# A change to a kernel

A Trainium2 kernel in raw Bass. Each change is traced through the code before it is run; then its result is given, and at the end why.

## The inputs

From the reference program:

~~~python
D_MODEL = 1024
BATCH = 1
SEQ = 1024
DEPTH = 1
CHUNK = 64
N_MEM = 256
EPS = 1e-6
GLA_HEADS = 4
GLA_DK = 64
GLA_DV = 128
GLA_WIDTH = GLA_HEADS * GLA_DV
GLA_KW = GLA_HEADS * GLA_DK
GATE_RANK = 16
GATE_TAU = 16.0
SG_WIDTH = D_MODEL - GLA_WIDTH
SG_GROUPS = 4
SG_GROUP_CH = SG_WIDTH // SG_GROUPS
SG_BLOCK = 128
X_HEADS = 4
X_HEAD_DIM = D_MODEL // X_HEADS
D_FF = -(-8 * D_MODEL // (3 * 256)) * 256
OFF_Q = 0
OFF_K = OFF_Q + GLA_KW
OFF_V = OFF_K + GLA_KW
OFF_G = OFF_V + GLA_WIDTH
OFF_A = OFF_G + GLA_WIDTH
OFF_U = OFF_A + GATE_RANK
OFF_SV = OFF_U + SG_WIDTH
D_IN = OFF_SV + SG_WIDTH
kernel_name = "hybrid_gla_gmlp_memxattn_sandwich"
_drawn_inputs = setup_inputs
def setup_inputs(seed: int = 0) -> dict:
    key = jax.random.key(seed)
    ks = jax.random.split(key, 24)
    L = DEPTH
    def w(k, shape, fan_in):
        return jax.random.normal(k, shape, jnp.float32) * (fan_in ** -0.5)
    def gain(k, shape):
        return 1.0 + 0.02 * jax.random.normal(k, shape, jnp.float32)
    def small(k, shape):
        return 0.02 * jax.random.normal(k, shape, jnp.float32)
    return {
        "x": jax.random.normal(ks[0], (BATCH, SEQ, D_MODEL), jnp.float32),
        "mem": jax.random.normal(ks[1], (BATCH, N_MEM, D_MODEL), jnp.float32),
        "norm_mix_pre": gain(ks[2], (L, D_MODEL)),
        "w_in": w(ks[3], (L, D_MODEL, D_IN), D_MODEL),
        "w_gate_up": w(ks[4], (L, GATE_RANK, GLA_KW), GATE_RANK),
        "b_gate": 0.5 + 0.1 * jax.random.normal(ks[5], (L, GLA_KW), jnp.float32),
        "gla_onorm": gain(ks[6], (L, GLA_WIDTH)),
        "sg_ln_g": gain(ks[7], (L, SG_WIDTH)),
        "sg_ln_b": small(ks[8], (L, SG_WIDTH)),
        "w_spatial": 0.5 * w(ks[9], (L, SG_GROUPS, SG_BLOCK, SG_BLOCK), SG_BLOCK),
        "b_spatial": gain(ks[10], (L, SG_GROUPS, SG_BLOCK)),
        "w_out": w(ks[11], (L, GLA_WIDTH + SG_WIDTH, D_MODEL), GLA_WIDTH + SG_WIDTH),
        "norm_mix_post": gain(ks[12], (L, D_MODEL)),
        "norm_x_pre": gain(ks[13], (L, D_MODEL)),
        "norm_mem": gain(ks[14], (L, D_MODEL)),
        "w_xq": w(ks[15], (L, D_MODEL, D_MODEL), D_MODEL),
        "w_xkv": w(ks[16], (L, D_MODEL, 2 * D_MODEL), D_MODEL),
        "w_xo": w(ks[17], (L, D_MODEL, D_MODEL), D_MODEL),
        "norm_x_post": gain(ks[18], (L, D_MODEL)),
        "norm_ffn_pre": gain(ks[19], (L, D_MODEL)),
        "w_ffn_gu": w(ks[20], (L, D_MODEL, 2 * D_FF), D_MODEL),
        "w_ffn_down": w(ks[21], (L, D_FF, D_MODEL), D_FF),
        "norm_ffn_post": gain(ks[22], (L, D_MODEL)),
    }
def setup_inputs(seed=0):
    import zlib
    import numpy as np
    out = dict(_drawn_inputs(seed))
    spreads = {}
    factors = {'gla_onorm': 5.458,
     'sg_ln_g': 8.0,
     'sg_ln_b': 8.0,
     'b_spatial': 5.197,
     'norm_mix_post': 3.613,
     'norm_x_pre': 4.205,
     'norm_mem': 2.992,
     'norm_x_post': 13.821,
     'norm_ffn_pre': 11.247,
     'norm_ffn_post': 22.961}
    for name, (base, spread) in spreads.items():
        noise = np.random.default_rng([zlib.crc32(name.encode()), seed]).standard_normal(out[name].shape)
        drawn = base * np.exp(spread * noise) if base else spread * noise
        out[name] = __import__('jax').numpy.asarray(drawn.astype(out[name].dtype))
    for name, factor in factors.items():
        out[name] = (out[name] * factor).astype(out[name].dtype)
    return out
~~~

## The kernel

This version passes the check below. Parts that the changes do not touch are left out, as marked.

~~~python
from contextlib import ExitStack
import concourse.bass as bass
from concourse import mybir
F32 = mybir.dt.float32
F32R = mybir.dt.float32r
ACT = mybir.ActivationFunctionType
ALU = mybir.AluOpType
AX = mybir.AxisListType
P = 128
EPS = 1e-6
CHUNK = 64
HEADS = 4
DK, DV = 64, 128
RANK = 16
GATE_TAU = 16.0
# ... lines 16 to 18 left out
def build(nc, x, x_t, mem, mem_t, w_in, w_a, w_gate_up, b_gate, sg_ln_g, sg_ln_b,
          w_spatial, w_out, norm_mix_post, w_xq, w_xkv,
          w_xo, norm_x_post, norm_ffn_pre, w_ffn_gu, w_ffn_down, norm_ffn_post, out):
    _, T, D = x.shape
    NM = mem.shape[1]
    KT, TT, MT = D // P, T // P, NM // P
    CW = 512
    GW = HEADS * DV
    KW = HEADS * DK
# ... lines 28 to 40 left out
    t_dram = [{name: nc.dram_tensor(f"block_{st}_{name}", [2, P, 2 * CW], F32, kind="Internal").ap()
# ... lines 42 to 86 left out
    STEPS = []
# ... lines 88 to 154 left out
        at = {("xq", 1): [("xq", 0, j) for j in (0, 2, 4, 6)],
              ("xv", 0): [("xq", 1, j) for j in (1, 2, 4, 5)]}.get((name, b))
# ... lines 157 to 186 left out
    with ctx:
        base = (nc.sbuf_base + 63) // 64 * 64
        K = 1024
        at = {}
# ... lines 191 to 197 left out
        def place(name, shape, dt, offset):
            return nc.alloc_sbuf_tensor_at(name, shape, dt, offset=offset)
        def little(name, shape, dt=F32):
            size = 4
            for s in shape[1:]:
                size *= s
            o = small[0]
            small[0] += (size + 31) // 32 * 32
            assert small[0] <= nc.sbuf_usable_end, small[0] - nc.sbuf_usable_end
            return place(name, shape, dt, o)
# ... lines 208 to 212 left out
        raw_act = place("raw_act", [P, KT, T], F32, at["act_hi"])
        memT_raw = place("memT_raw", [P, KT, NM], F32, at["act_hi"])
        xT_raw = place("xT_raw", [P, KT, T], F32, at["act_lo"])
# ... lines 216 to 220 left out
        wo_raw = place("wo_raw", [P, KT, CW], F32, at["w_lo"] + 16 * K)
        b_at = [(at["raw"], at["raw"] + 4 * K), (at["raw"] + 8 * K, at["gain"]),
                (at["w_lo"], at["w_lo"] + 4 * K), (at["w_lo"] + 8 * K, at["w_lo"] + 12 * K)]
# ... lines 224 to 226 left out
        s_at = {"s1": at["w_lo"] + 16 * K, "s2": at["w_hi"] + 16 * K, "s3": at["w_hi"]}
        s_hi = {n: place(n + "_hi", [P, 4, CW], F32R, o)[:, :, :] for n, o in s_at.items()}
        s_lo = {n: place(n + "_lo", [P, 4, CW], F32R, o + 8 * K)[:, :, :] for n, o in s_at.items()}
        s_raw = {n: place(n + "_raw", [P, 4, CW], F32, o + 8 * K)[:, :, :] for n, o in s_at.items()}
# ... lines 231 to 234 left out
        kv_lo = place("kv_lo", [P, 2 * KT, NM], F32R, at["resid"] + 16 * K)
        half = place("half", [P, TT, CW], F32, at["half"])
        memT_hi = place("memT_hi", [P, KT, NM], F32R, at["half"])
        memT_lo = place("memT_lo", [P, KT, NM], F32R, at["half"] + 8 * K)
# ... lines 239 to 251 stand in the diff
        ident = little("ident", [P, P])
# ... lines 253 to 258 stand in the diff
        NVEC = sum(w for _, w in VECTORS)
        mem_first = place("mem_first", [P, NVEC + 4 * NM], F32, at["columns"])
        columns = mem_first[:, 0:NVEC]
        assert 4 * NVEC == at["act_hi"] - at["columns"]
# ... lines 263 to 270 left out
        mhalf = little("mhalf", [P, 4])
        ss = little("ss", [P, 2, 4])
        ssh = little("ssh", [P, TT])
        var = little("var", [P, 4])
        rstd = little("rstd", [P, 4, 4])
        mem_rstd, x_rstd, x_eps = little("mem_rstd", [P, MT]), little("x_rstd", [P, TT]), little("x_eps", [P, TT])
        bn = little("bn", [P, 6])
        mv = little("mv", [P, 2, 2])
        top = little("top", [P, 2, 2])
        den = little("den", [P, 2, 2])
        wraw = [[place("wraw0", [P, 2, CW], F32, at["raw"]), place("wraw1", [P, 2, CW], F32, at["raw"] + 4 * K)],
                [place("wraw2", [P, 2, CW], F32, at["resid"] + 16 * K), place("wraw3", [P, 2, CW], F32, at["tok"])]]
        gain_pre = place("gain_pre", [P, D], F32, at["raw"] + 8 * K)
        t2 = [place(f"t2_{i}", [P, CW], F32, at["gain"] + 2 * i * K) for i in range(2)]
# ... lines 285 to 355 left out
        def z_psum(t):
            return ps[:, (Z, O)[t % 2], 0:KW]
# ... lines 358 to 366 left out
        def sem(name):
            return ctx.enter_context(nc.semaphore(name))
        raw_landed = [sem(f"raw_landed{i}") for i in range(NRAW_DEEP)]
        gu_landed = [raw_landed[2 * i:2 * i + 2] for i in range(3)]
        small_landed, part_landed = sem("small_landed"), sem("part_landed")
# ... lines 372 to 375 left out
        consts = sem("consts")
# ... lines 377 to 381 left out
        ws_landed, ws_ready = sem("ws_landed"), sem("ws_ready")
        hi_split, lo_split = sem("hi_split"), sem("lo_split")
        squared, rstd_ready, xh_ready = sem("squared"), sem("rstd_ready"), sem("xh_ready")
        tr_done, tr_hi, tr_lo, tr_lower = sem("tr_done"), sem("tr_hi"), sem("tr_lo"), sem("tr_lower")
# ... lines 386 to 391 stand in the diff
        u_done, state_ready, o_done, gla_ready = (sem("u_done"), sem("state_ready"), sem("o_done"),
                                                  sem("gla_ready"))
        bn_ready, ln_ready, sg_done, mix_ready = sem("bn_ready"), sem("ln_ready"), sem("sg_done"), sem("mix_ready")
        b_landed, b_hi_done, b_lo_done = [sem(f"b_landed{i}") for i in range(4)], sem("b_hi_done"), sem("b_lo_done")
# ... lines 396 to 437 left out
        def bank(n, w=CW):
            return ps[:, n % MM_BANKS, 0:w]
# ... lines 440 to 498 left out
        def _(sp):
# ... lines 500 to 522 left out
            def block_in(q):
# ... lines 524 to 528 left out
                if name in ("p1", "p2", "p3"):
                    src = w_in[v + {"p1": 0, "p2": 2, "p3": 6}[name] + h]
                else:
                    t = {"p6": "t2", "p5": "t1", "p7": "t3", "p4": "t4"}[name]
                    sp.wait_ge(t_summed, 128 * st + {"t1": 48, "t2": 80, "t3": 96, "t4": 128}[t])
                    src = t_dram[st][t][h]
# ... lines 535 to 674 left out
        def _(pool):
            own = [0]
            def link(ins):
                own[0] += 1
                ins.then_inc(pool_own, 1)
                pool.wait_ge(pool_own, own[0])
# ... lines 681 to 684 left out
            pool.memset(wg[:, :], 0.0).then_inc(pool_own, 1)
            own[0] = 5
            pool.wait_ge(pool_own, 5)
            pool.affine_select(out=ident[:, :], in_=ident[:, :], compare_op=ALU.not_equal, fill=1.0,
                               base=0, pattern=[[-1, P]], channel_multiplier=1).then_inc(consts, 1)
            link(pool.affine_select(out=later[:, :], in_=later[:, :], compare_op=ALU.is_gt, fill=0.0,
                                    base=0, pattern=[[-1, P]], channel_multiplier=1))
            pool.memset(later[CHUNK:P, 0:CHUNK], 0.0).then_inc(consts, 1)
            pool.memset(inchunk[0:CHUNK, 0:1], 1.0).then_inc(consts, 1)
            pool.memset(inchunk[CHUNK:P, 1:2], 1.0).then_inc(consts, 1)
            pool.wait_ge(consts, 4)
            def rstd_of(job):
# ... lines 697 to 701 left out
                else:
                    pool.wait_ge(squared, squares(job))
                    s = squares(job) - 1
                    if kind == "gla":
                        n = 4
                        link(pool.tensor_scalar(var[:, 0:4], ss[:, s % 2, 0:4], x_eps[:, t:t + 1], None, ALU.add))
                    else:
# ... lines 709 to 713 left out
                        link(pool.tensor_scalar(var[:, 0:1], ss[:, s % 2, 0:1], other, EPS,
# ... lines 715 to 719 left out
                elif kind == "x":
                    dst = x_rstd[:, t:t + 1]
                    link(pool.tensor_scalar(x_eps[:, t:t + 1], var[:, 0:1], EPS, None, ALU.mult))
# ... lines 723 to 725 left out
            def store(n):
# ... lines 727 to 729 left out
                    pool.wait_ge(free_act, free_count(SNO["xo", b, r], "act"))
                else:
                    pool.wait_ge(free_dve, free_count(SNO["xq", b, r], "dve"))
                pool.dma_start((o_dram if o else s_dram)[4 * b + r // 2][:, r % 2 * CW:(r % 2 + 1) * CW],
# ... lines 734 to 740 stand in the diff
                return ap.rearrange("j p n -> p j n")
            def block_sum(st, r):
                t, v = t_dram[st], (4, 12)[st]
                b11, b21, b12, b22 = (w_in[v + o:v + o + 2] for o in (0, 2, 4, 6))
                dst, src, add = (("t1", b11, False), ("t3", b22, False), ("t1", b12, True), ("t2", t["t1"], False),
# ... lines 746 to 748 left out
                if add:
                    pool.dma_start(rows(t[dst]), rows(src), accum_op=ALU.add).then_inc(t_summed, 16)
                else:
                    pool.dma_start(rows(t[dst]), rows(src)).then_inc(t_summed, 16)
            for n in range(len(STEPS)):
                if n == X_SUMMED:
                    for no in range(9):
# ... lines 756 to 762 stand in the diff
                for t in X_SQUARE.get(n, ()):
                    rstd_of(("x", t))
                if n in at_step:
                    store(at_step[n])
            pool.wait_ge(squared, squares(("x", 7)))
            pool.memset(state[:, 1, 1, :, :], 0.0).then_inc(consts, 1)
            pool.wait_ge(consts, 7)
# ... lines 770 to 777 left out
            pool.tensor_tensor(out=s_raw["s3"], in0=s_raw["s3"], in1=s_tmp["s3"],
                               op=ALU.subtract).then_inc(s3_made, 1)
# ... lines 780 to 794 left out
            for i in range(FT):
# ... lines 796 to 818 left out
                pool.tensor_tensor(out=s2b, in0=p5, in1=r11, op=ALU.subtract).then_inc(pool_sums, 1)
# ... lines 820 to 822 left out
                pool.tensor_tensor(out=s4b, in0=u2, in1=s2b, op=ALU.subtract).then_inc(pool_sums, 1)
# ... lines 824 to 833 left out
        def _(act):
            own = [0]
            def link(ins):
                own[0] += 1
                ins.then_inc(act_own, 1)
                act.wait_ge(act_own, own[0])
# ... lines 840 to 856 left out
            def in_square(g):
# ... lines 858 to 860 left out
                if kind == "mem" or t + 2 < TT:
                    u = t if kind == "mem" else t + 2
                    act.dma_start(tok[:, t % 2, :], xd[u]).then_inc(tok_landed[t % 2], 16)
            def tr_evac(g):
# ... lines 865 to 869 left out
                if g[0] == "xn3":
# ... lines 871 to 874 left out
                    if t < 4:
                        act.wait_ge(x_back[t], 32)
                        halves = ps[:, b0:b0 + 2, :].rearrange("p b (k n) -> p k b n", k=KT)
                        nc.scalar.activation(resid[:, t, :].rearrange("p (k b n) -> p k b n", k=KT, b=2), halves,
                                             ACT.Copy).then_inc(x_raw, 1)
                        nc.scalar.activation(act_hi[:, :, cols].rearrange("p k (b n) -> p k b n", b=2), halves,
                                             ACT.Copy).then_inc(tr_hi, 2)
                    else:
                        act.wait_ge(x_back[t], 32)
                        nc.scalar.activation(resid[:, t, 0:CW].rearrange("p (a n) -> p a n", a=4), both[:, 0:4, :],
                                             ACT.Copy).then_inc(tr_hi, 1)
# ... lines 886 to 888 left out
                        nc.scalar.activation(act_hi[:, 4:8, cols], both[:, 4:8, :], ACT.Copy).then_inc(tr_hi, 1)
                    return
                for b in range(2):
                    nc.scalar.activation(tr_target(g, b, True), tr_bank(g, b), ACT.Copy).then_inc(tr_hi, 1)
# ... lines 893 to 896 left out
            def gate(t):
                act.wait_ge(z_read, t + 1)
                zt = resid[:, t, 0:KW]
# ... lines 900 to 902 left out
            def evac(n):
                kind, b, t = STEPS[n]
                if kind in ("xk", "xv"):
                    act.wait_ge(mm_done, n + 1)
                    f = 4 * b + t + (KT if kind == "xv" else 0)
                    nc.scalar.activation(kv_hi[:, f, :], bank(n, NM), ACT.Copy).then_inc(kv_hi_done, 1)
                elif kind == "xo":
# ... lines 910 to 915 left out
                    nc.scalar.activation(stage_of(m), bank(n), ACT.Copy,
                                         scale=mem_rstd[:, t % MT:t % MT + 1]).then_inc(free_act, 1)
                elif kind == "k":
                    act.wait_ge(mm_done, n + 1)
                    if t == 0:
                        act.wait_ge(consts, 6)
# ... lines 922 to 929 stand in the diff
                        gate(t - 2)
                elif kind in ("vg", "su"):
                    block_evac(n, int(kind == "su"), BLOCKS[b], t)
                elif kind in ("wo", "o"):
                    act.wait_ge(mm_done, n + 1)
                    if b == 0:
                        act.wait_ge(xx_act, 24)
                        m = y_first(kind, t)
                        nc.scalar.activation(JUNK, bank(n), ACT.Square, scale=D ** -0.5,
                                             accum_out=ssh[:, t:t + 1]).then_inc(y_squared, 1)
                        act.wait_ge(y_squared, m)
                    else:
                        square((kind + "_y", t), [bank(n)])
                elif kind == "s":
                    act.wait_ge(top_ready, 8 * b + t + 1)
                    dst = half[:, t, :] if b == 0 else tok[:, t % 2, 0:CW]
                    if b == 1 and t >= 2:
                        act.wait_ge(tr_done, TRNO["probs", t - 2] + 1)
                    for h in range(2):
                        ins = nc.scalar.activation(dst[:, h * NM:(h + 1) * NM], bank(n)[:, h * NM:(h + 1) * NM],
                                                   ACT.Exp, bias=top[:, t % 2, h:h + 1], scale=XD ** -0.5,
# ... lines 951 to 955 left out
            def block_evac(n, st, name, i):
                lo, up = x_rstd[:, i:i + 1], x_rstd[:, 4 + i:5 + i]
# ... lines 958 to 961 left out
                if name == "p1":
# ... lines 963 to 967 left out
                    nc.scalar.activation(half[:, i, :], ps[:, i, :], ACT.Copy, scale=lo).then_inc(xx_act, 1)
                    if st == 0 and i < 2:
                        gate(TT - 2 + i)
                elif name == "p6":
                    act.wait_ge(gla_ready if st else kdec_ready, i + 1)
                    nc.scalar.activation(resid[:, i, cs], ps[:, i, :], ACT.Copy, scale=lo).then_inc(xx_act, 1)
                elif name == "p5":
                    act.wait_ge(gla_ready if st else kdec_ready, 5 + i)
                    nc.scalar.activation(resid[:, 4 + i, cs], rolling(i), ACT.Copy, scale=up).then_inc(rl_act, 1)
                else:
                    if st:
                        act.wait_ge(u_done, 5 + i)
                    nc.scalar.activation(half[:, 4 + i, :], ps[:, i, :], ACT.Gelu_apprx_tanh if st else ACT.Copy,
                                         scale=up).then_inc(xx_act, 1)
            def block_finish(st, name, i):
# ... lines 983 to 991 left out
                elif name == "p7":
                    act.wait_ge(xx_dve, 4 * st + i + 1)
                    v = resid[:, 4 + i, cs]
                    nc.scalar.activation(v, v, ACT.Gelu_apprx_tanh if st else ACT.Silu, scale=-1.0).then_inc(
                        u_ready if st else g_ready, 1)
            def suffix(t):
                act.wait_ge(suf_done, t + 1)
                b = suf_psum(t)
                nc.scalar.activation(resid[:, t, KW:2 * KW], ps[:, b, 0:KW], ACT.Exp,
                                     scale=1.0 / GATE_TAU).then_inc(act_own, 1)
                nc.scalar.activation(decay[:, t, :], ps[:, b, KW:KW + 4], ACT.Exp,
                                     scale=1.0 / GATE_TAU).then_inc(suf_read, 1)
                own[0] += 1
            def readout(t):
# ... lines 1006 to 1010 left out
                nc.scalar.activation(resid[:, t, CW:D].rearrange("p (a b n) -> p b a n", a=2, b=2),
                                     ps[:, U:O + 1, 2 * P:2 * P + 2 * DV].rearrange("p b (a n) -> p b a n", a=2),
                                     ACT.Copy).then_inc(o_read, 1)
                act.wait_ge(o_read, t + 1)
                square(("gla", t), [o_row(t, h) for h in range(HEADS)], spare[:, :])
            def block_split(q):
# ... lines 1017 to 1023 left out
                nc.scalar.activation(b_hi[q % 4][:, :, :], b_raw[q % 4][:, :, :], ACT.Copy).then_inc(b_hi_done, 1)
            def s1_scale():
                act.wait_ge(xt_landed[0], 48)
                for k in range(4):
                    v = s_tmp["s1"][:, k, :]
                    nc.scalar.activation(v, v, ACT.Copy, scale=pre["mix"][:, 4 + k:5 + k]).then_inc(s1_scaled, 1)
            def s_split(name):
                if name == "s3":
                    act.wait_ge(s3_made, 1)
                    for k in range(4):
                        nc.scalar.activation(s_hi[name][:, k, :], s_raw[name][:, k, :], ACT.Copy,
                                             scale=pre["mix"][:, k:k + 1]).then_inc(s_hi_done, 1)
                    return
                act.wait_ge(s_made, 4 * S_NO[name] + 4)
                nc.scalar.activation(s_hi[name], s_raw[name], ACT.Copy).then_inc(s_hi_done, 1)
# ... lines 1039 to 1041 left out
            def ring_in(n):
# ... lines 1043 to 1051 left out
                nc.scalar.activation(w_hi[:, 1, n % RING, :], b_of(kind, i), ACT.Copy).then_inc(ring_hi, 1)
            def pair_in(n):
# ... lines 1054 to 1061 left out
                nc.scalar.activation(pair_at(m, True), pairs[n % 4], ACT.Copy).then_inc(ring_hi, 2)
            def sum1_in(t):
                act.wait_ge(s1_sum, t - 3)
                act.wait_ge(resid_ready, TT + (4 if t < 7 else 8))
                nc.scalar.activation(sums12_hi[:, t - 4, 0:4, :], resid[:, t, 0:CW].rearrange("p (a n) -> p a n", a=4),
                                     ACT.Copy).then_inc(s1_hi, 1)
            def sum2_in(t):
                act.wait_ge(s2_sum, t - 3)
                nc.scalar.activation(sums12_hi[:, t - 4, 4:8, :], resid[:, t, CW:D].rearrange("p (a n) -> p a n", a=4),
                                     ACT.Copy).then_inc(s2_hi, 1)
# ... lines 1072 to 1110 left out
            def xt_split(k):
# ... lines 1112 to 1119 left out
                nc.scalar.activation(act_hi[:, k, :], xT_raw[:, k, :], ACT.Copy,
                                     scale=pre["mix"][:, k:k + 1]).then_inc(xt_hi, 1)
            nc.scalar.preload_act_table_set("natural_log_exp_and_others")
            for h in range(2):
                act.wait_ge(mem_landed[h], 16)
                for k in ((0, 1), (4, 5, 6, 7))[h]:
                    nc.scalar.activation(memT_hi[:, k, :], mem_raw(k), ACT.Copy,
                                         scale=pre["mem"][:, k:k + 1]).then_inc(mem_hi, 1)
# ... lines 1128 to 1228 left out
        def _(dve):
            own = [0]
            def link(ins):
                own[0] += 1
                ins.then_inc(dve_own, 1)
                dve.wait_ge(dve_own, own[0])
            def xh(g):
# ... lines 1236 to 1239 left out
                src = resid[:, t, :]
# ... lines 1241 to 1244 left out
                if kind == "xn3":
                    dve.wait_ge(gains_landed, 80)
                    nc.vector.scalar_tensor_tensor(out=tok[:, t % 2, :], in0=src, scalar=r, in1=gain_pre[:, :],
                                                   op0=ALU.mult, op1=ALU.mult).then_inc(xh_ready, 1)
                    return
                nc.vector.tensor_scalar(tok[:, t % 2, :], src, r, None, ALU.mult).then_inc(xh_ready, 1)
            def tr_evac(g):
                n = TRNO[g]
                if g[0] == "xn3":
# ... lines 1254 to 1257 left out
                    if t < 4:
                        dve.wait_ge(tr_hi, 2 * n + 2)
                        hi, lo = (w[:, :, cols].rearrange("p k (b n) -> p k b n", b=2) for w in (act_hi, act_lo))
                        nc.vector.tensor_tensor(lo, ps[:, b0:b0 + 2, :].rearrange("p b (k n) -> p k b n", k=KT),
                                                hi.bitcast(F32), ALU.subtract).then_inc(tr_lo, 2)
# ... lines 1263 to 1270 left out
                    nc.vector.tensor_tensor(a[:, 0:4, :], a[:, 0:4, :], both[:, 0:4, :],
                                            ALU.subtract).then_inc(dve_own, 1)
# ... lines 1273 to 1278 left out
                    nc.vector.tensor_tensor(b[:, 4:8, :], both[:, 4:8, :], a[:, 0:4, :],
                                            ALU.subtract).then_inc(s2_sum, 1)
# ... lines 1281 to 1284 left out
                    nc.vector.tensor_tensor(act_lo[:, 4:8, cols], both[:, 4:8, :],
                                            act_hi[:, 4:8, cols].bitcast(F32), ALU.subtract).then_inc(tr_lo, 2)
                    dve.wait_ge(s2_sum, t - 3)
                    nc.vector.tensor_tensor(a[:, 4:8, :], a[:, 4:8, :], b[:, 4:8, :],
                                            ALU.subtract).then_inc(s4_sum, 1)
                    return
                for b in range(2):
                    dve.wait_ge(tr_hi, 2 * n + b + 1)
                    nc.vector.tensor_tensor(tr_target(g, b, False), tr_bank(g, b),
                                            tr_target(g, b, True).bitcast(F32), ALU.subtract).then_inc(tr_lo, 1)
# ... lines 1295 to 1312 left out
            def gate_rows(t):
# ... lines 1314 to 1316 left out
                nc.vector.tensor_copy(aT[:, t * P:(t + 1) * P], a_psum(t)).then_inc(a_ready, 1)
            def gate(t):
                dve.wait_ge(z_done, t + 1)
                zm, za = resid[:, t, KW:2 * KW], resid[:, t, 0:KW]
                link(nc.vector.tensor_scalar(zm, z_psum(t), 0.0, None, ALU.min))
                nc.vector.scalar_tensor_tensor(out=za, in0=zm, scalar=2.0, in1=z_psum(t),
                                               op0=ALU.mult, op1=ALU.subtract).then_inc(z_read, 1)
                dve.wait_ge(gate_l, t + 1)
                nc.vector.tensor_tensor(za, zm, za, ALU.subtract).then_inc(loga_ready, 1)
            def evac(n):
                kind, b, t = STEPS[n]
                if kind in ("xk", "xv"):
                    f = 4 * b + t + (KT if kind == "xv" else 0)
                    dve.wait_ge(kv_hi_done, f + 1)
                    nc.vector.tensor_tensor(kv_lo[:, f, :], bank(n, NM), kv_hi[:, f, :].bitcast(F32),
                                            ALU.subtract).then_inc(free_dve, 1)
                elif kind == "xq":
# ... lines 1334 to 1338 left out
                    nc.vector.tensor_tensor(stage_of(m), bank(n), mem_rows, ALU.mult).then_inc(free_dve, 1)
                elif kind == "q":
                    pair, hf = 1 - t // 2, t % 2
                    dve.wait_ge(mm_done, n + 1)
                    o = CW + KW + pair * P
                    nc.vector.tensor_scalar(resid[:, 4 * hf:4 * hf + 4, o:o + P],
# ... lines 1345 to 1350 stand in the diff
                        gate(t - 2)
                elif kind in ("vg", "su"):
                    block_add(n, int(kind == "su"), BLOCKS[b], t)
                    if kind == "vg" and b == 0 and t < 2:
# ... lines 1355 to 1357 left out
                elif kind in ("wo", "o"):
# ... lines 1359 to 1369 left out
                    if b == 0:
                        nc.vector.tensor_tensor(dst, bank(n), gain[:, 0:CW], ALU.mult).then_inc(free_dve, 1)
                    else:
                        nc.vector.tensor_tensor(spare[:, :], bank(n), gain[:, CW:D], ALU.mult).then_inc(free_dve, 1)
                        dve.wait_ge(free_dve, free_count(n, "dve"))
                        return lambda: residual(kind, t)
                elif kind == "s":
# ... lines 1377 to 1381 left out
                    nc.vector.tensor_scalar(top[:, t % 2, :], top[:, t % 2, :], -(XD ** -0.5), None,
                                            ALU.mult).then_inc(top_ready, 1)
# ... lines 1384 to 1397 left out
            def block_add(n, st, name, i):
# ... lines 1399 to 1403 left out
                if name == "p2":
                    dve.wait_ge(xx_act, 12 * st + i + 1)
                    v = half[:, i, :]
                    nc.vector.scalar_tensor_tensor(out=v, in0=rolling(i), scalar=lo, in1=v,
                                                   op0=ALU.mult, op1=ALU.add).then_inc(rl_dve, 1)
                    return
                if name == "p7":
                    dve.wait_ge(rl_act, 4 * st + i + 1)
                    v = resid[:, 4 + i, cs]
                    nc.vector.scalar_tensor_tensor(out=v, in0=ps[:, i, :], scalar=up, in1=v,
                                                   op0=ALU.mult, op1=ALU.subtract).then_inc(xx_dve, 1)
                    return
                v = resid[:, i, cs]
                if name == "p5":
                    dve.wait_ge(rl_act, 4 * st + i + 1)
                    dve.wait_ge(xx_act, 12 * st + 4 + i + 1)
                    nc.vector.scalar_tensor_tensor(out=v, in0=rolling(i), scalar=lo, in1=v,
                                                   op0=ALU.mult, op1=ALU.subtract).then_inc(rl_dve, 1)
                    return
                dve.wait_ge(rl_dve, 12 * st + 4 + i + 1)
                nc.vector.scalar_tensor_tensor(out=v, in0=rolling(i), scalar=lo, in1=v,
                                               op0=ALU.mult, op1=ALU.add).then_inc(rl_dve, 1)
            def decayed_keys(t):
# ... lines 1427 to 1429 left out
                nc.vector.tensor_tensor(kk, kk, resid[:, t, KW:2 * KW], ALU.mult).then_inc(kdec_ready, 1)
# ... lines 1431 to 1473 left out
            def block_split(q):
                dve.wait_ge(b_hi_done, q + 1)
                nc.vector.tensor_tensor(b_lo[q % 4][:, :, :], b_raw[q % 4][:, :, :], b_hi[q % 4][:, :, :].bitcast(F32),
                                        ALU.subtract).then_inc(b_lo_done, 1)
# ... lines 1478 to 1531 left out
            def pair_out(n):
                m = ORDER[n]
                dve.wait_ge(ring_hi, NPROD + 2 * n + 2)
                nc.vector.tensor_tensor(pair_at(m, False), pairs[n % 4], pair_at(m, True).bitcast(F32),
                                        ALU.subtract).then_inc(ring_lo, 2)
            def sum1_out(t):
                up = slice(t * P, (t + 1) * P)
                dve.wait_ge(s1_hi, t - 3)
                nc.vector.tensor_tensor(act_hi[:, 0:4, up], resid[:, t, 0:CW].rearrange("p (a n) -> p a n", a=4),
                                        sums12_hi[:, t - 4, 0:4, :].bitcast(F32), ALU.subtract).then_inc(s1_ready, 1)
            def sum2_out(t):
                up = slice(t * P, (t + 1) * P)
                dve.wait_ge(s2_hi, t - 3)
                nc.vector.tensor_tensor(act_lo[:, 0:4, up], resid[:, t, CW:D].rearrange("p (a n) -> p a n", a=4),
                                        sums12_hi[:, t - 4, 4:8, :].bitcast(F32), ALU.subtract).then_inc(s2_ready, 1)
            def sum34_out(t):
# ... lines 1548 to 1550 left out
                nc.vector.tensor_tensor(sums34_lo[:, :, cols], resid[:, j, :].rearrange("p (a n) -> p a n", a=8),
                                        sums34_hi[:, :, cols].bitcast(F32), ALU.subtract).then_inc(s34_ready, 1)
            def gu_sum1(i):
                for h in range(2):
                    dve.wait_ge(gu_landed[gu_set(i)][h], gu_count(i, h))
                nc.vector.tensor_tensor(gate_up(i, 2), gate_up(i, 0), gate_up(i, 2),
                                        ALU.subtract).then_inc(t_done[i % 2], 1)
            def gu_sum3(i):
                nc.vector.tensor_tensor(gate_up(i, 0), gate_up(i, 1), gate_up(i, 0),
                                        ALU.subtract).then_inc(t_done[i % 2], 1)
            def gu_sum2(i):
                dve.wait_ge(t_done[i % 2], 4 * (i // 2) + 1)
                nc.vector.tensor_tensor(t2[i % 2][:, :], gate_up(i, 1), gate_up(i, 2), ALU.subtract).then_inc(t_done[i % 2], 1)
            def gu_sum4(i):
                dve.wait_ge(t_done[i % 2], 4 * (i // 2) + 3)
                nc.vector.tensor_tensor(gate_up(i, 3), gate_up(i, 3), t2[i % 2][:, :], ALU.subtract).then_inc(t_done[i % 2], 1)
            def gu_add(n):
# ... lines 1568 to 1572 left out
                elif kind == "p3":
# ... lines 1574 to 1579 left out
                    nc.vector.tensor_tensor(u, u, p1b[i % 2], ALU.mult).then_inc(h0_done, 1)
# ... lines 1581 to 1584 left out
                elif kind == "p4":
                    dve.wait_ge(up1_done, i + 1)
                    dve.wait_ge(silu1_done, i + 1)
                    nc.vector.tensor_tensor(p5b[i % 3], p5b[i % 3], g1b[i % 2], ALU.mult).then_inc(h1_done, 1)
            def wd_sum(k, s):
                if s == 0:
                    dve.wait_ge(wd_landed, 32 * (k + 1))
                    nc.vector.tensor_tensor(wd[0], wd[1], wd[0], ALU.subtract).then_inc(wd_summed, 1)
                    nc.vector.tensor_tensor(wd[1], wd[3], wd[1], ALU.subtract).then_inc(wd_summed, 1)
                    return
                dve.wait_ge(wd_summed, 4 * k + 2)
                nc.vector.tensor_tensor(wd[3], wd[3], wd[0], ALU.subtract).then_inc(wd_summed, 1)
                dve.wait_ge(wd_summed, 4 * k + 3)
                nc.vector.tensor_tensor(wd[2], wd[2], wd[3], ALU.subtract).then_inc(wd_summed, 1)
# ... lines 1599 to 1605 left out
            def xt_split(k):
                dve.wait_ge(xt_hi, XT_NO[k] + 1)
                nc.vector.scalar_tensor_tensor(out=act_lo[:, k, :], in0=xT_raw[:, k, :],
                                               scalar=pre["mix"][:, k:k + 1], in1=act_hi[:, k, :].bitcast(F32),
                                               op0=ALU.mult, op1=ALU.subtract).then_inc(xt_lo, 1)
            dve.wait_ge(mem_landed[0], 16)
            for k in (2, 3):
                nc.vector.tensor_scalar(memT_hi[:, k, :], mem_raw(k), pre["mem"][:, k:k + 1], None,
                                        ALU.mult).then_inc(mem_hi_dve, 1)
            for h in range(2):
                dve.wait_ge(mem_landed[h], 16)
                for k in range(4 * h, 4 * h + 4):
                    wait_mem_hi(dve, k)
                    nc.vector.scalar_tensor_tensor(out=memT_lo[:, k, :], in0=mem_raw(k),
                                                   scalar=pre["mem"][:, k:k + 1], in1=memT_hi[:, k, :].bitcast(F32),
                                                   op0=ALU.mult, op1=ALU.subtract).then_inc(mem_lo, 1)
# ... lines 1622 to 1624 left out
            for n in range(len(STEPS)):
# ... lines 1626 to 1664 left out
                if n == 5:
                    dve.wait_ge(consts, 1)
                    dve.wait_ge(rstd_ready, JNO["mem", 1] + 1)
                    for t in range(MT):
                        nc.vector.tensor_scalar(mem_cols[:, t, :], ident[:, :], 0.0, mem_rstd[:, t:t + 1],
                                                ALU.mult, ALU.add).then_inc(mem_cols_ready, 1)
# ... lines 1671 to 1673 left out
                        nc.vector.tensor_copy(mem_rows[:, h * NM:(h + 1) * NM],
                                              ps[:, TR, 0:NM]).then_inc(mem_rows_ready, 1)
                if STEPS[n] == ("xo", 1, 7):
                    dve.wait_ge(ws_landed, 16)
# ... lines 1678 to 1683 stand in the diff
                    link(nc.vector.tensor_copy(wa_hi, raw_a[:, :, :]))
                    nc.vector.tensor_tensor(wa_lo, raw_a[:, :, :], wa_hi.bitcast(F32),
                                            ALU.subtract).then_inc(wa_ready, 1)
                if then:
# ... lines 1688 to 1732 left out
            def final(t):
# ... lines 1734 to 1740 left out
                if h == 0:
                    nc.vector.tensor_tensor(two, two, gain_post[:, CW:D], ALU.mult).then_inc(scaled_done, 1)
                nc.vector.tensor_tensor(dst, one, gain_post[:, 0:CW], ALU.mult).then_inc(scaled_done, 1)
# ... lines 1744 to 1746 left out
                for part, src in ((1, two), (0, dst)) if h else ((0, dst), (1, two)):
                    dve.wait_ge(scaled_done, 2 * t + 2 if h == 0 else t + 9 - part)
                    cs = slice(part * CW, (part + 1) * CW)
                    nc.vector.scalar_tensor_tensor(out=resid[:, t, cs], in0=src, scalar=r, in1=resid[:, t, cs],
                                                   op0=ALU.mult, op1=ALU.add).then_inc(final_ready, 1)
# ... lines 1752 to 1761 left out
            for t in range(TT):
                if t == 4:
                    for u in range(4):
                        c = c22[u // 2][:, u % 2, :]
                        dve.wait_ge(c22_squared, u + 1)
                        nc.vector.tensor_tensor(c, c, gain_post[:, CW:D], ALU.mult).then_inc(scaled_done, 1)
                final(t)
        @block.tensor
        def _(pe):
# ... lines 1771 to 1775 left out
            def transposes(g):
# ... lines 1777 to 1793 left out
                for j, s in enumerate(tr_source(g)):
# ... lines 1795 to 1799 left out
                    for b in range(2):
                        rows = slice(b * CHUNK, (b + 1) * CHUNK)
                        ins = nc.tensor.transpose(ps[:, bank0 + b, j * CHUNK:(j + 1) * CHUNK], s[rows, :],
                                                  ident[rows, rows])
                ins.then_inc(tr_done, 1)
            def linear(n, t, w=CW, off=0):
                c = chunk_of(STEPS[n])
                s = c % 2
                for k in range(KT):
                    if n == FIRST[c] and k % 2 == 0:
                        pe.wait_ge(lo_split, splits(4 * c + k // 2))
                    ks = slice(t * P, (t + 1) * P)
                    ins = three(bank(n, w), (act_hi[:, k, ks], act_lo[:, k, ks]),
                                (w_hi[:, s, k, off:off + w], w_lo[:, s, k, off:off + w]), k == 0, k == KT - 1)
                    if n == len(STEPS) - 1 and k == 3:
# ... lines 1815 to 1830 stand in the diff
                nc.tensor.matmul(ps[:, O, 0:P], ident[:, :], ident[:, :], start=True, stop=True)
            def first_keys(n, t):
                fs = slice(t * P, (t + 1) * P)
                dst = bank(n, NM)
# ... lines 1835 to 1951 left out
            for n, (kind, b, t) in enumerate(STEPS):
# ... lines 1953 to 1987 left out
                elif kind == "xq":
# ... lines 1989 to 1993 left out
                    for h in range(2):
                        for f in range(2):
                            fo = 2 * h + f
                            ins = three(bank(n)[:, h * NM:(h + 1) * NM],
# ... lines 1998 to 2000 left out
                elif kind == "xo":
# ... lines 2002 to 2004 left out
                    for f in range(2):
# ... lines 2006 to 2008 left out
                        ins = three(bank(n), tuple(v[:, KT + k, m * P:(m + 1) * P] for v in (kv_hi, kv_lo)),
                                    (w_hi[:, s, k, :], w_lo[:, s, k, :]), f == 0, f == 1)
                    ins.then_inc(mm_done, 1)
                elif kind == "q":
# ... lines 2013 to 2015 left out
                    for k in range(KT):
                        if t == 0 and k % 2 == 0:
                            pe.wait_ge(lo_split, splits(4 * c + k // 2))
                        qs, ts = slice(pair * P, (pair + 1) * P), slice(hf * CW, (hf + 1) * CW)
                        ins = three(bank(n), (w_hi[:, s, k, qs], w_lo[:, s, k, qs]),
                                    (act_hi[:, k, ts], act_lo[:, k, ts]), k == 0, k == KT - 1)
                    ins.then_inc(mm_done, 1)
                elif kind == "k":
                    if t == 0:
                        pe.wait_ge(wa_ready, 1)
                    linear(n, t, RANK + KW, KW - RANK)
                    if t:
                        turn_gate(t - 1)
                    if t >= 2:
                        gate(t - 2)
                else:
                    first = {"wo": "mix", "s": "xn2", "o": "probs"}.get(kind)
# ... lines 2033 to 2157 left out
~~~

## The check

Each version is built for the chip and then run in the instruction-level simulator with its race detector on. The run must end, and the outputs must be finite and agree with the reference within bounds. A version can fail by a data race, a semaphore race, a deadlock, NaN or inf, wrong values, a read of memory that it has not written, or a refusal by the build. The simulator fills memory that was never written with NaN and refuses most reads of bytes that still belong to an earlier tile.

## Change 1, to the kernel above

~~~diff
--- before.py
+++ after.py
@@ -239,13 +239,14 @@
         raw_a = place("raw_a", [P, KT, RANK], F32, at["half"])
         tok = place("tok", [P, 2, D], F32, at["tok"])
         state = place("state", [P, 2, 2, 2, P], F32, at["tok"])
-        aT = place("aT", [P, T], F32, at["tok"] + 4 * K)
+        aT = place("aT", [P, T], F32R, at["tok"] + 4 * K)
         gain = place("gain", [P, D], F32, at["gain"])
         gain_ln = place("gain_ln", [P, D], F32, at["tok"] + 4 * K)
         spare = place("spare", [P, CW], F32, at["spare"])
         stage = place("stage", [P, 3, CW], F32, at["gain"])
         stage_a = [place(f"stage_a{i}", [P, CW], F32, at["act_hi"] + (24 + 2 * i) * K) for i in range(3)]
         a_rows = place("a_rows", [P, 2, P], F32, at["spare"])
+        a_parts = place("a_parts", [P, 2, P], F32R, at["spare"])
         stage_b = place("stage_b", [P, 3, CW], F32, at["half"] + 8 * K)
         wa_hi, wa_lo = (w[:, CNO[("qk", 0)] % 2, :, KW - RANK:KW] for w in (w_hi, w_lo))
         wsT = little("wsT", [P, HEADS, P])
@@ -253,6 +254,7 @@
         later = little("later", [P, P])
         inchunk = little("inchunk", [P, 2])
         wg = little("wg", [P, KW])
+        wg_parts = little("wg_parts", [P, KW], F32R)
         decay = little("decay", [P, TT, 4])
         mix_neg = little("mix_neg", [P, 4])
         VECTORS = [("mem", KT), ("mix", KT), ("x", KT), ("gla", HEADS), ("bsp", HEADS)]
@@ -386,6 +388,7 @@
         mm_done, free_act, free_dve = sem("mm_done"), sem("free_act"), sem("free_dve")
         kv_hi_done, wa_ready = sem("kv_hi_done"), sem("wa_ready")
         a_read, a_turned, a_ready = sem("a_read"), sem("a_turned"), sem("a_ready")
+        a_lo, wg_ready = sem("a_lo"), sem("wg_ready")
         z_done, z_read, gate_e, gate_l, loga_ready = (sem("z_done"), sem("z_read"), sem("gate_e"),
                                                       sem("gate_l"), sem("loga_ready"))
         suf_done, suf_read, kdec_ready = sem("suf_done"), sem("suf_read"), sem("kdec_ready")
@@ -734,7 +737,8 @@
                                stage_of(n)).then_inc(stored[stage_no(n)], 16)
             rstd_of(("mem", 0))
             rstd_of(("mem", 1))
-            for r, src in ((0, w_gate_up[0]), (CHUNK, b_gate[0:1, :])):
+            for r, src in ((0, w_gate_up[0]), (RANK, w_gate_up[0]), (2 * RANK, w_gate_up[0]),
+                           (2 * 32, b_gate[0:1, :]), (3 * 32, b_gate[0:1, :])):
                 pool.dma_start(wg[r:r + src.shape[0], :], src).then_inc(small_landed, 16)
             at_step = {SNO["xo" if n >= 16 else "xq", n % 16 // 8, n % 8]: n for n in range(32)}
             def rows(ap):
@@ -756,7 +760,8 @@
                         pool.wait_ge(stored[no], 16 * stage_uses(no, 32))
                     pool.memset(a_rows[:, :, :], 0.0).then_inc(consts, 1)
                     pool.wait_ge(consts, 5)
-                    pool.memset(a_rows[:, :, CHUNK:CHUNK + 1], 1.0).then_inc(consts, 1)
+                    pool.memset(a_rows[:, :, CHUNK:].rearrange("p g (j r) -> p g j r", j=2)[:, :, :, 0:1],
+                                1.0).then_inc(consts, 1)
                     pool.wait_ge(consts, 6)
                     block_sum(0, 0)
                     block_sum(0, 1)
@@ -922,8 +927,9 @@
                     act.wait_ge(rstd_ready, JNO["x", t] + 1)
                     if t >= 2:
                         act.wait_ge(a_turned, t - 1)
-                    nc.scalar.activation(a_rows[:, t % 2, 0:RANK], bank(n, RANK), ACT.Copy,
-                                         scale=x_rstd[:, t:t + 1]).then_inc(a_read, 1)
+                    for c in (0, 2 * RANK):
+                        nc.scalar.activation(a_parts[:, t % 2, c:c + RANK], bank(n, RANK), ACT.Copy,
+                                             scale=x_rstd[:, t:t + 1]).then_inc(a_read, 1)
                     nc.scalar.activation(resid[:, t, CW:CW + KW], bank(n)[:, RANK:RANK + KW],
                                          ACT.Copy, scale=x_rstd[:, t:t + 1]).then_inc(free_act, 1)
                     if t >= 2:
@@ -1345,6 +1351,10 @@
                                             bank(n).rearrange("p (t n) -> p t n", t=4), DK ** -0.5, None,
                                             ALU.mult).then_inc(free_dve, 1)
                 elif kind == "k":
+                    dve.wait_ge(a_read, 2 * t + 1)
+                    nc.vector.scalar_tensor_tensor(out=a_parts[:, t % 2, RANK:2 * RANK], in0=bank(n, RANK),
+                                                   scalar=x_rstd[:, t:t + 1], in1=a_rows[:, t % 2, 0:RANK],
+                                                   op0=ALU.mult, op1=ALU.subtract).then_inc(a_lo, 1)
                     if t:
                         gate_rows(t - 1)
                     if t >= 2:
@@ -1678,6 +1688,12 @@
                     nc.vector.memset(wsT[CHUNK:P, :, 0:CHUNK], 0.0).then_inc(ws_ready, 1)
                 if STEPS[n] == ("q", 0, 0):
                     link(nc.vector.tensor_scalar(mix_neg[:, :], pre["mix"][:, 0:4], -1.0, None, ALU.mult))
+                if STEPS[n] == ("q", 0, 1):
+                    dve.wait_ge(small_landed, 16 * 5)
+                    link(nc.vector.tensor_copy(wg_parts[:, :], wg[:, :]))
+                    for r in (slice(32, 64), slice(96, P)):
+                        nc.vector.tensor_tensor(wg_parts[r, :], wg[r, :], wg_parts[r, :].bitcast(F32),
+                                                ALU.subtract).then_inc(wg_ready, 1)
                 if STEPS[n] == ("q", 0, 2):
                     dve.wait_ge(part_landed, 16)
                     dve.wait_ge(mm_done, SNO["q", 0, 1] + 1)
@@ -1815,16 +1831,16 @@
                         transposes(("xn3", 6))
                 ins.then_inc(mm_done, 1)
             def turn_gate(t):
-                pe.wait_ge(a_read, t + 1)
+                pe.wait_ge(a_read, 2 * t + 2)
+                pe.wait_ge(a_lo, t + 1)
                 nc.tensor.transpose(a_psum(t), a_rows[:, t % 2, :], ident[:, :]).then_inc(a_turned, 1)
             def gate(t):
                 if t == 0:
-                    pe.wait_ge(small_landed, 16 * 2)
-                    pe.wait_ge(consts, 7)
+                    pe.wait_ge(wg_ready, 2)
                 elif t >= 2:
                     pe.wait_ge(z_read, t - 1)
                 pe.wait_ge(a_ready, t + 1)
-                nc.tensor.matmul(z_psum(t), aT[:, t * P:(t + 1) * P], wg[:, :],
+                nc.tensor.matmul(z_psum(t), aT[:, t * P:(t + 1) * P], wg_parts[:, :],
                                  start=True, stop=True).then_inc(z_done, 1)
             pe.wait_ge(consts, 1)
             for _ in range(WARM):
~~~

### Trace

1. The diff, hunk by hunk.
- `aT` becomes F32R, same place.
- New `a_parts` [P, 2, P] F32R at `at["spare"]`, the same bytes as `a_rows`.
- New `wg_parts` [P, 256] F32R, 1 KiB per partition from `little`.
- New semaphores `a_lo`, `wg_ready`.
- GpSimd loads `wg` with five DMAs: rows 0:16, 16:32, 32:48, 64, 96; `small_landed` ends at 80.
- The ones memset on `a_rows` covers columns 64 and 96.
- ScalarE writes `a_parts` columns 0:16 and 32:48 from `bank(n, RANK)`; `a_read` rises 2 per tile.
- VectorE, in the "k" step, reads `bank(n, RANK)` and `a_rows[:, t % 2, 0:RANK]`, and writes `a_parts` columns 16:32, raising `a_lo`.
- VectorE at ("q", 0, 1) splits `wg` into `wg_parts`.
- TensorE: `turn_gate` waits on `a_read` 2t+2 and `a_lo` t+1. `gate(0)` waits on `wg_ready` 2 and loses its waits on `small_landed` and `consts` 7. The matmul reads `wg_parts`.

2. Do the values add up? Columns of `a_parts` are: 0:16 hi(a), 16:32 lo(a), 32:48 hi(a), 64 and 96 one, the rest zero. Rows of `wg_parts` are: 0:32 the rounded `w_gate_up` twice, 32:48 its remainder, 64 the rounded bias, 96 the bias remainder. Rows 48:64 and 97:128 give 0 − 0. The product is hi·hi + lo·hi + hi·lo + b_hi + b_lo, which matches the original gate up to the lo·lo term. The values are sound.

3. `wg_parts` ordering. All five DMAs share `small_landed`, and the wait is the full count `16 * 5`, so no partial sum meets it. The `wg` memset is ordered before the DMAs by `pool.wait_ge(pool_own, 5)`. The `link` orders the copy before both subtractions. Their two SBUF inputs start on the same partition (32, then 96). Rows 32:64 and 96:128 are disjoint, and TensorE waits for the full 2. This closes.

4. The dropped `pe.wait_ge(consts, 7)`. Increment 7 is the `state` memset. The matmul in `gate` reads `aT` and `wg_parts` and touches no `state` bytes. The lines where TensorE or VectorE later read `state` are left out.

5. Space. The 1 KiB `wg_parts` goes against `sbuf_usable_end`, but the sizes are left out and the total cannot be formed.

6. The bank in step "k", t = 0. `linear(n, t, RANK + KW, KW - RANK)` writes columns 0:272 of `bank(n)` on all 128 partitions and raises `mm_done`. ScalarE then issues three instructions on that one bank with no wait between them:
- A1: `a_parts[:, 0, 0:16]` from `bank(n, RANK)`, `a_read` → 1.
- A2: `a_parts[:, 0, 32:48]` from `bank(n, RANK)`, `a_read` → 2.
- A3: `resid[:, t, CW:CW + KW]` from `bank(n)[:, 16:272]`, raising `free_act`.

VectorE has `dve.wait_ge(a_read, 2 * t + 1)`, which is 1, and then reads `in0=bank(n, RANK)`.

7. Is that VectorE read ordered against A2 and A3? The wait is met when A1 completes. A2 and A3 come after A1 on the ScalarE queue and wait on nothing from VectorE. VectorE waits on neither `a_read` 2 nor `free_act` before its read. The hunk's context shows the new wait directly under `elif kind == "k":`, so no other line stands between. In the passing code, the paired evacuation for "xk" has VectorE wait on `kv_hi_done`, raised by ScalarE's only read of that bank, so the two engines take turns. Here ScalarE still has two reads of the bank ahead of it. The Trainium skill, "PSUM — Partial Sum Buffer", states that two engines on one bank and quadrant at once raise a collision error. It counts read against read, and also disjoint columns. A2 reads the same columns as VectorE and A3 reads neighbouring ones, on all four quadrants. Nothing orders the pair.

8. The same pattern over the loop. At t = 3 VectorE waits for 7, while A2 raises 8 and A3 follows. At t = 7 it waits for 15, with A2 raising 16. The unordered pair recurs on all eight tiles.

9. Is the bank released before VectorE has read it? ScalarE frees it with `free_act` at A3. The new VectorE instruction raises only `a_lo`, not `free_dve`. TensorE waits on `a_lo` t+1 in `turn_gate(t)`, which runs after `linear(n + 1, t + 1)`. The bank of tile t is next written at step n + MM_BANKS. For MM_BANKS of 2 or more, that write follows the wait on the TensorE queue, which closes the question for t up to 6. The value of MM_BANKS and the place of `turn_gate(7)` are left out.

10. SBUF slots of `a_parts`. VectorE's read of columns 0:16 follows A1 by `a_read` 2t+1. A2 writes columns 32:48, which VectorE does not touch. On slot reuse, ScalarE has `act.wait_ge(a_turned, t - 1)` before A1(t). For t = 2 that is the transpose of tile 0. VectorE's write follows A1(t), so it also follows that transpose. A1(t+2) overwrites columns that VectorE read at t; the transpose of t waited on `a_lo` t+1, which orders them. The memsets come first through `act.wait_ge(consts, 6)`. `x_rstd` is ordered through ScalarE's `rstd_ready` wait, which precedes A1. The transpose waits for 2t+2 and t+1, which cover all three column groups.

11. Names. GpSimd writes all of `a_rows` under that name. ScalarE and VectorE then write parts as `a_parts`, and VectorE and TensorE read them as `a_rows`. Both are fixed placements over the same bytes, like the other overlapping `place` calls. Every byte read is written beforehand. Whether a read across names is refused is not shown by the printed lines. If it were refused, that would happen at the same VectorE instruction as in step 7.

12. Is there a cycle? VectorE's `evac(k, t)` needs A1(t). A1(t) needs `mm_done`, `rstd_ready` and `a_turned` t−1. TensorE's order is `linear(t)`, `turn_gate(t-1)`, `gate(t-2)`. `turn_gate(t-1)` needs `a_lo` t, which VectorE raises at the head of its step t−1. `gate(t-2)` needs `a_ready` t−1 from `gate_rows(t-2)` in that same step. ScalarE's `gate(t-2)` comes after A1(t) and needs `z_read`, which VectorE raises in step t after its new instruction. Every wait points backward. The `small_landed` wait depends on DMAs that GpSimd issues before its step loop. No deadlock appears.

13. Operands. Both matmul operands are F32R and are written by compute engines with F32R outputs. The DMAs still land in the F32 `wg`. The new VectorE instruction has one PSUM tensor input, which is allowed. The transpose keeps F32 operands.

14. Weighing. Values, counts and SBUF ordering hold. The fault that holds on every schedule is step 7: VectorE's read of `bank(n, RANK)` is released by `a_read` 2t+1 while ScalarE still has two reads of that bank ahead, first at t = 0. Below it rank a refusal over space or over the aliased names, neither shown by the printed lines. The forecast is a PSUM bank conflict reported as a data race.

Verdict before the run: it fails with a data race (chance of passing: 17 in 100).

### Result

The version read memory that it had not written, or went out of bounds.

~~~text
RuntimeError: Attempt to read data for sbuf tensor a_rows_98 (id: 55) accessed memory that's potentially conflicting with
  - a_parts_99 (line 199, 
~~~

## Trying a fix

Step 11 left this refusal open. The message, cut after "(line 199,", says that a read as `a_rows_98` (id 55) meets bytes held by `a_parts_99`; line 199 belongs to `a_parts_99` and is the `return` in `place`. GpSimd fills the bytes as `a_rows`. ScalarE then writes columns 0:16 and 32:48 as `a_parts`. The first read as `a_rows` is VectorE's `in1=a_rows[:, t % 2, 0:RANK]`; the transpose in `turn_gate` would be the next. The change's second `place` set this off. A repair can give every access one tensor. The transpose spans both the memset columns and the split ones. Making `a_rows` an F32 view of `a_parts` puts both readers and both memsets on one tensor. `wg_parts` is already read back under its own name.

~~~diff
--- before.py
+++ after.py
@@ -246,6 +246,6 @@
         stage = place("stage", [P, 3, CW], F32, at["gain"])
         stage_a = [place(f"stage_a{i}", [P, CW], F32, at["act_hi"] + (24 + 2 * i) * K) for i in range(3)]
-        a_rows = place("a_rows", [P, 2, P], F32, at["spare"])
         a_parts = place("a_parts", [P, 2, P], F32R, at["spare"])
+        a_rows = a_parts[:, :, :].bitcast(F32)
         stage_b = place("stage_b", [P, 3, CW], F32, at["half"] + 8 * K)
         wa_hi, wa_lo = (w[:, CNO[("qk", 0)] % 2, :, KW - RANK:KW] for w in (w_hi, w_lo))
~~~

All writes and reads of the 1 KiB now name one tensor, with the same addresses, shapes and semaphores, so the refusal should go. The view is sliced and rearranged after its bitcast, which should build. The main risk is step 7: VectorE and ScalarE still read `bank(n, RANK)` unordered, and this patch does not touch that. Both only read, so a data race report is less likely than a pass. Chance of passing: 72 in 100.

The patched version failed with a data race.

~~~text
PsumBankConflict: PSUM bank conflict (core 0): DVE READ(ps) and the earlier Activation READ(ps) both use PSUM bank 1, partitions 0-31, and nothing orders them: the earlier instruction is Activation instruction #119 and engine DVE is only synchronized with Activation instructions through #117. Two engines may not access one 2048-byte PSUM bank within the same 32-partition quadrant at the same time, reads included and whether or not their bytes overlap (here partitions 0-127 on Activation and 0-127 on DVE): the bank is one single-ported RAM per partition and the hardware does not arbitrate. On trn2 the NEFF runs to completion and NRT reports TRAINIUM_NC_ERROR_TYPE_PSUM_COLLISION (NRT_EXEC_COMPLETED_WITH_ERR, code 1004), a colliding read can return corrupted data and a colliding Activation or DVE write is mostly dropped; measured for every pairing of a PE write, an Activation read or write and a DVE read or write in one block, clean across quadrants and across banks. Order the two with a semaphore wait, or put them on different banks. (neuron-cc's scheduler fences such pairs, in a pass 
~~~

### A second try, on top of the first

The first fault is gone; another that it hid now shows, the one in step 7. The message, cut near its end, sets a DVE READ of `ps` against Activation instruction #119, both on bank 1, with DVE synchronized only through #117. That fits `a_read` 1 from the first read at t = 0 as #117, the read into columns 32:48 as #118 and the read into `resid` as #119. The change's `dve.wait_ge(a_read, 2 * t + 1)` covers only the first. Waiting for 2t+2 alone leaves #119 loose, and letting VectorE wait for `free_act` would put its read after the signal that releases the bank. A repair has to fit VectorE's read between the second and third ScalarE reads: VectorE waits for 2t+2, and ScalarE waits for `a_lo` t+1 before the read that raises `free_act`.

~~~diff
--- before.py
+++ after.py
@@ -931,4 +931,5 @@
                         nc.scalar.activation(a_parts[:, t % 2, c:c + RANK], bank(n, RANK), ACT.Copy,
                                              scale=x_rstd[:, t:t + 1]).then_inc(a_read, 1)
+                    act.wait_ge(a_lo, t + 1)
                     nc.scalar.activation(resid[:, t, CW:CW + KW], bank(n)[:, RANK:RANK + KW],
                                          ACT.Copy, scale=x_rstd[:, t:t + 1]).then_inc(free_act, 1)
@@ -1352,5 +1353,5 @@
                                             ALU.mult).then_inc(free_dve, 1)
                 elif kind == "k":
-                    dve.wait_ge(a_read, 2 * t + 1)
+                    dve.wait_ge(a_read, 2 * t + 2)
                     nc.vector.scalar_tensor_tensor(out=a_parts[:, t % 2, RANK:2 * RANK], in0=bank(n, RANK),
                                                    scalar=x_rstd[:, t:t + 1], in1=a_rows[:, t % 2, 0:RANK],
~~~

The three engines now take turns on each bank, and `free_act` also vouches for VectorE's read, the last tile included. The counts match: `a_read` rises by 2 and `a_lo` by 1 per tile. The new risk is a cycle, since ScalarE now waits for VectorE within a step. VectorE's instruction needs nothing that ScalarE issues later in that step, by the printed lines; left-out work before it, or a further hidden fault, remains possible. Chance of passing: 80 in 100.

The patched version passed the check.

The run confirms both mends: the check found no refused read across names, and semaphore waits now order the bank reads. The first patch leaves the program's addresses and order as they were, so it only quiets the check; the second cures the bank conflict, which the first forecast had called "less likely than a pass". The patch was not run on a chip. No part of the change is lost. Two sentences of the tries went too far. "All writes and reads of the 1 KiB now name one tensor" holds for the gate rows only: `spare` is placed at the same offset and is written under its own name elsewhere. And VectorE's read did not have to stand between the second and third ScalarE reads: a place between the first and second, with ScalarE's wait on `a_lo` before the second, would order the bank reads too.

## Why change 1 failed

Two rules decide the case. From the first message and the check's description: most reads through one tensor are refused where another tensor may hold the bytes, even at the same address. Before the change, ScalarE wrote these columns under `a_rows` itself, so the transpose met a single name. By the code, only the checker objects to this read, which follows its write by `a_read` (not run on a chip).

From the second message, and from the Trainium skill, "PSUM — Partial Sum Buffer": two engines may not use one bank and quadrant at the same time, reads included, so a semaphore has to order them. Before the change, the printed "k" evacuation of that bank was ScalarE's alone, and VectorE did not read it there. The failing version was not run on a chip.

The trace in hindsight. Step 7 was right: once the names were mended, the check reported the unordered bank reads, under the kind that the verdict named. The first result hid this fault behind the read across names.

Step 11 reached that place and let it go: "Whether a read across names is refused is not shown by the printed lines." It took `a_parts` to be "like the other overlapping `place` calls" without checking whether any of those is read under a name other than its last writer's. "Every byte read is written beforehand" holds for bytes, not for names. The check's description says that most reads of bytes that still belong to an earlier tile are refused. The diff prints a write to `a_parts` followed by `in1=a_rows[:, t % 2, 0:RANK]` on the same columns. That gave reason to rank the refusal first, since the same VectorE instruction makes both the `a_rows` read and the bank read. Step 14 ranked it below the bank conflict instead, so the verdict named the wrong kind for the first run.

Step 9 left tile 7 open. With the patch, `free_act` itself follows VectorE's read, so that tile no longer rests on where `turn_gate(7)` stands. The counts in steps 3, 6 and 8 recount correctly.

To carry over. When a change places a second tensor over the same SBUF bytes to obtain another dtype, list for each read the name that last wrote those bytes. Most reads under a different name are refused by the simulator even when a semaphore orders them, whereas a `bitcast` view of the one tensor passed here. When the change also gives a second engine a read of a PSUM bank, order it against every access of the first engine to the same bank and 32-partition quadrant, and let the next writer of the bank wait, through one signal or several, for every reader.
